# A change to a kernel

A Trainium2 kernel in raw Bass. Each change is traced through the code before it is run; then its result is given, and at the end why.

## The inputs

From the reference program:

~~~python
D_MODEL = 1024
BATCH = 1
SEQ = 512
DEPTH = 2
DEC_BATCH = 8
DEC_SEQ = 1
PAST_LEN = 2048
PAGE_SIZE = 128
MIX_HALF = D_MODEL // 2
SC_WIDTH = MIX_HALF
SC_K = 3
GLA_HEADS = 4
GLA_DV = MIX_HALF // GLA_HEADS
GLA_DK = GLA_DV // 2
GLA_RANK = 16
GLA_TAU = 16.0
GLA_CHUNK = 16
FOX_HEADS = 8
FOX_HD = MIX_HALF // FOX_HEADS
Q_BLOCK = 128
FOX_BIAS_LO = 3.0
FOX_BIAS_HI = 12.0
CF_WIDTH = MIX_HALF
CF_K = 31
D_FF = ((8 * D_MODEL + 3 * 256 - 1) // (3 * 256)) * 256
DN_ALPHA = (2 * DEPTH) ** 0.25
DN_BETA = (8 * DEPTH) ** -0.25
EPS = 1e-5
AB_SPLITS = (SC_WIDTH, SC_WIDTH, SC_WIDTH, GLA_HEADS * GLA_DK, GLA_HEADS * GLA_DK, GLA_HEADS * GLA_DV, GLA_HEADS * GLA_DV, GLA_RANK)
CD_SPLITS = (FOX_HEADS * FOX_HD, FOX_HEADS * FOX_HD, FOX_HEADS * FOX_HD, FOX_HEADS, CF_WIDTH, CF_WIDTH)
F32 = jnp.float32
kernel_name = 'hybrid_conv_gla_fox_conformer_step'
~~~

The reference program's inputs, by name, type and shape:

~~~text
x_prompt: float32 [1, 512, 1024]
x_sample: float32 [8, 1, 1024]
state_conv_a: float32 [8, 2, 512]
state_gla: float32 [8, 4, 64, 128]
cache_k: float32 [160, 128, 8, 64]
cache_v: float32 [160, 128, 8, 64]
cache_logf: float32 [160, 128, 8]
state_conv_d: float32 [8, 30, 512]
page_table: int32 [8, 16]
ab_w_in: float32 [1024, 3088]
ab_conv_w: float32 [3, 512]
gla_w_gate2: float32 [16, 256]
gla_b_gate: float32 [256]
gla_norm_g: float32 [128]
ab_w_out: float32 [1024, 1024]
cd_w_in: float32 [1024, 2568]
fox_b_f: float32 [8]
cf_conv_w: float32 [31, 512]
cf_conv_b: float32 [512]
cf_ln_g: float32 [512]
cf_ln_b: float32 [512]
cd_w_out: float32 [1024, 1024]
ffn_w_in: float32 [2, 1024, 5632]
ffn_w_out: float32 [2, 2816, 1024]
ln_g: float32 [2, 2, 1024]
ln_b: float32 [2, 2, 1024]
~~~

## The kernel

This version passes the check below. Parts that the changes do not touch are left out, as marked.

~~~python
from contextlib import ExitStack
import numpy as np
import concourse.bass as bass
from concourse import mybir
F32 = mybir.dt.float32
F32R = mybir.dt.float32r
BF16 = mybir.dt.bfloat16
I32 = mybir.dt.int32
ALU = mybir.AluOpType
ACT = mybir.ActivationFunctionType
AX = mybir.AxisListType.X
P = 128
D = 1024
KD = D // P
TP = 512
TS = 8
T = TP + TS
HT = T // 2
# ... lines 19 to 39 left out
TILES_CD = 20
AB_V, AB_Q, AB_K, AB_CG, AB_HV, AB_BG, AB_G = 0, 4, 6, 8, 12, 16, 20
CD_Q, CD_K, CD_V, CD_GATE, CD_A = 0, 4, 8, 12, 16
CD_GROUPS = (CD_Q, CD_GATE, CD_A, CD_K, CD_V)
STEPS = 16
TAPS_BESIDE = {(2, 1): 3, (2, 2): 4, (2, 3): 4, (3, 0): 2, (3, 1): 2, (3, 2): 2, (3, 3): 6,
               (4, 0): 5, (4, 1): 6, (4, 2): 5, (4, 3): 4}
STEP_TAPS = (4, 5, 7, 6, 7, 6, 7, 6, 7, 7, 6, 7, 6, 0, 0, 0)
CONV_AT = 13
# ... lines 49 to 58 left out
def bass_hybrid_step(nc, A, O):
    with ExitStack() as ctx:
# ... lines 61 to 65 left out
        TB = T * 4
# ... lines 67 to 92 left out
        rstd = keep("rstd", [P, T])
# ... lines 94 to 101 left out
        small_c = keep("small_c", [P, 64])
# ... lines 103 to 107 left out
        eps_c = keep("eps_c", [P, 1])
# ... lines 109 to 111 left out
        ident = con[:, 0:128]
        ones = con[:, 128:256]
# ... lines 114 to 122 left out
        gate_t = keep("gate_t", [P, T])
        hid_t = keep("hid_t", [P, T])
        assert base + small[0] <= nc.sbuf_usable_end, (base + small[0], nc.sbuf_usable_end)
        sq = at("sq", [P, KD, T], o_z + 12 * TB)
# ... lines 127 to 153 left out
        pj2 = at("pj2", [P, TILES_CD, T], o_z)
# ... lines 155 to 162 left out
        squares_d = at("squares_d", [P, 4, T], o_z + CD_A * TB)
# ... lines 164 to 187 left out
        ps = ctx.enter_context(nc.psum_tensor("ps", [P, 8, 512], F32))
# ... lines 189 to 198 left out
        acc_free = [sem(f"acc_free{i}") for i in range(2)]
# ... lines 200 to 205 left out
        ln_added = sem("ln_added")
        ln_middle = sem("ln_middle")
        ln_squared = sem("ln_squared")
        ln_sum = sem("ln_sum")
        ln_centered = sem("ln_centered")
        ln_sq = sem("ln_sq")
        ln_var = sem("ln_var")
        ln_veps = sem("ln_veps")
        ln_std = sem("ln_std")
        ln_scaled = sem("ln_scaled")
        ln_out = sem("ln_out")
        ln_sq_added = sem("ln_sq_added")
# ... lines 218 to 257 left out
        m_part, m_rows, r_ready, past_copied, l_copied = (
            sem(n) for n in ("m_part", "m_rows", "r_ready", "past_copied", "l_copied"))
        cv_mean, cv_centered, cv_sq, cv_var, cv_taken, cv_std, cv_scaled, cv_out = (
            sem(n) for n in ("cv_mean", "cv_centered", "cv_sq", "cv_var", "cv_taken", "cv_std", "cv_scaled", "cv_out"))
        block = ctx.enter_context(nc.Block())
        PH = {}
# ... lines 264 to 270 left out
        def halves(ap):
            return ap.rearrange("p (h n) -> p h n", h=2)
        @block.sync
        def _(sp):
# ... lines 275 to 277 left out
            def weight_slot(name, i, j, first=False):
                if not first:
                    sp.wait_ge(w_rest, PH[name][0] + 4 * i + j + 1 - RAW)
# ... lines 281 to 346 left out
            sp.wait_ge(slot_used, SPLIT + PH["cd_in"][0] + TILES_CD)
# ... lines 348 to 363 left out
        def _(act):
            own = [0]
            def link(ins):
                own[0] += 1
                ins.then_inc(act_own, 1)
                act.wait_ge(act_own, own[0])
# ... lines 370 to 413 left out
            def scaled_and_rounded(name, idx, i, j):
# ... lines 415 to 418 left out
                act.wait_ge(acc_free[m % 2], (t + m) // 2 + 2)
# ... lines 420 to 434 left out
            def halves_before_ln(name, idx, inside=None):
                s, _, t, _ = PH[name]
                at = PARAM_AT["ln_gb"] + 16 * LN_OF[idx]
                def of_tile(m):
                    act.wait_ge(acc_free[m % 2], (t + KD + m) // 2 + 2)
# ... lines 440 to 444 left out
                    nc.scalar.activation(xh[:, m, 0:T], x[:, m, :], ACT.Copy, scale=par[:, at + 2 * m:at + 2 * m + 1])\
# ... lines 446 to 457 left out
            def squares(idx, part):
                for k in range(4 * part, 4 * part + 4):
                    act.wait_ge(ln_centered, LN_BASE[idx] + k + 1)
                    nc.scalar.activation(sq[:, k, :], x[:, k, :], ACT.Square).then_inc(ln_sq, 1)
            def deviation(idx):
                act.wait_ge(ln_var, LN_OF[idx] + 1)
                nc.scalar.activation(halves(rstd[:]), ps[:, 4:6, 0:HT], ACT.Sqrt, bias=eps_c[:, 0:1], scale=1.0 / D)\
                    .then_inc(ln_std, 1)
            def scaled_row(idx, k):
                at = PARAM_AT["ln_gb"] + 16 * LN_OF[idx] + 2 * k
                act.wait_ge(ln_scaled, LN_BASE[idx] + k + 1)
                nc.scalar.activation(x[:, k, :], x[:, k, :], ACT.Identity, bias=par[:, at + 1:at + 2],
                                     scale=par[:, at:at + 1]).then_inc(ln_out, 1)
            def squares_of(idx):
                base = LN_BASE[idx]
                def after_tile(m):
                    for i in CENTERED_AT.get(m, ()):
                        act.wait_ge(ln_centered, base + i + 1)
                        if i >= 2:
                            act.wait_ge(ln_added, i - 1)
                        nc.scalar.activation((gate_t if i == 0 else hid_t)[:], x[:, CENTERED[i], :], ACT.Square).then_inc(ln_sq, 1)
                return after_tile
            def product_and_squares(name, idx):
                after_tile = squares_of(idx)
                product(name, lambda i, j: after_tile(2 * i + j // 2) if j % 2 == 1 else None, peeled=2)
            def normalise_last(idx):
# ... lines 484 to 490 stand in the diff
                m0 = 0 if name == "f0_in" else 22
                def gate(m, first=False):
                    t = gate_0 if first else gate_t
                    at = 2 if first else 0
                    act.wait_ge(gate_scaled, m0 + m + 1)
                    nc.scalar.activation(t[:], t[:], ACT.Silu, bias=wgb[:, at, 1:2]).then_inc(gate_ready, 1)
                def hidden(m, first=False):
                    act.wait_ge(hid_ready, m0 + m + 2)
                    nc.scalar.activation(hh[:, bass.ds(m, 1), :].rearrange("p o n -> p (o n)"), (up_0 if first else hid_t)[:], ACT.Copy)\
# ... lines 500 to 550 left out
            def linear_attention(i):
                if i == 0:
                    act.wait_ge(z_sum, 1)
                    for t in range(2):
                        last = nc.scalar.activation(halves(zpre[:, t, :]), ps[:, 4 + 2 * t:6 + 2 * t, 0:HT], ACT.Identity,
                                                    bias=par[:, PARAM_AT["b_gate"] + t:PARAM_AT["b_gate"] + t + 1])
# ... lines 557 to 559 left out
                    nc.scalar.activation(zexp[:], zexp[:], ACT.Ln, bias=1.0).then_inc(z_log, 1)
# ... lines 561 to 571 left out
                elif i == 5:
                    for j in range(2):
                        act.wait_ge(acc_free[j], TILES_AB // 2 + 1)
# ... lines 575 to 605 left out
            def outputs_of(two):
# ... lines 607 to 613 left out
                cols = slice(256 * two, 256 * two + 256)
                nc.scalar.activation(rms_sq[:, :, cols], gla_o[:, :, cols], ACT.Square).then_inc(rms_squared, 1)
# ... lines 616 to 619 left out
            def heads_beside(j):
                if j == 0:
                    outputs_of(0)
                elif j == 1:
                    outputs_of(1)
                    act.wait_ge(token_sum, 1)
                    nc.scalar.activation(rms_sq[:, :, TP:T], ps[:, 4, 32:32 + 4 * TS].rearrange("p (h b) -> p h b", h=4),
                                         ACT.Sqrt, bias=eps_c[:, 0:1], scale=1.0 / P).then_inc(rms_std, 1)
# ... lines 628 to 636 left out
            def forget_logits(h):
                act.wait_ge(f_sum, 2 * h + 2)
                nc.scalar.activation(frow[0][:, HT * h:HT * h + HT], ps[:, 4, 0:HT], ACT.Identity,
                                     bias=par_of("b_f", 1)).then_inc(f_read, 1)
# ... lines 641 to 643 left out
            def forget_gates():
# ... lines 645 to 647 left out
                nc.scalar.activation(frow[2][:], frow[1][:], ACT.Ln, bias=1.0).then_inc(f_log, 1)
            def shifted(i, j, done, func=ACT.Identity):
                act.wait_ge(cd_scaled, done + 1)
                dst = pj2[:, CD_GROUPS[i] + j, :]
                nc.scalar.activation(dst, dst, func, bias=wgb[:, 4 * i + j, 1:2]).then_inc(cd_done, 1)
# ... lines 653 to 691 left out
            def exps(n):
# ... lines 693 to 696 left out
                for h2 in range(2):
                    last = nc.scalar.activation(prob[:, b, h2, 0:w], ps[:, h2, 0:w], ACT.Exp, bias=tiny[:, 2 * b + h2:2 * b + h2 + 1],
                                                accum_out=tiny[:, 4 + 2 * b + h2:5 + 2 * b + h2])
                last.then_inc(exp_done, 1)
            def probabilities(n):
                w, b = P * (n % 4 + 1), n % 2
                act.wait_ge(r_ready, n + 1)
                for h2 in range(2):
                    last = nc.scalar.activation(prob[:, b, h2, 0:w], prob[:, b, h2, 0:w], ACT.Copy,
                                                scale=tiny[:, 8 + 2 * b + h2:9 + 2 * b + h2])
                last.then_inc(p_ready, 1)
            def turned_copy(n):
                w = P * (n % 4 + 1)
                act.wait_ge(p_turned, n + 1)
                if n >= 2:
                    act.wait_ge(pv_done, n - 1)
                nc.scalar.activation(prob_t[:, n % 2, :, 0:w], ps[:, 2:4, 0:w], ACT.Copy).then_inc(pt_copied, 1)
            def conv_squares(h):
                if h == 0:
                    act.wait_ge(conv_sent, 16)
                act.wait_ge(cv_centered, h + 1)
                nc.scalar.activation(squares_d[:, :, HT * h:HT * h + HT], pj2[:, CD_GATE:CD_GATE + 4, HT * h:HT * h + HT], ACT.Square)\
                    .then_inc(cv_sq, 1)
            def conv_deviation():
                act.wait_ge(cv_taken, 2)
                nc.scalar.activation(rstd[:], rstd[:], ACT.Sqrt, bias=eps_c[:, 0:1]).then_inc(cv_std, 1)
            def conv_out():
                g, b = par_of("cf_g", 4), par_of("cf_lb", 4)
                for k in range(4):
                    act.wait_ge(cv_scaled, k + 1)
                    nc.scalar.activation(pj2[:, CD_GATE + k, :], pj2[:, CD_GATE + k, :], ACT.Silu,
                                         bias=b[:, k:k + 1], scale=g[:, k:k + 1]).then_inc(cv_out, 1)
            value_tokens(0)
            value_tokens(1)
# ... lines 731 to 747 stand in the diff
            def conv_norm(j):
                if j == 0:
                    conv_deviation()
                elif j == 1:
                    conv_out()
                elif j == 2:
                    for k in range(4):
                        act.wait_ge(cv_out, k + 1)
                        split_rows(conv_hi, pj2[:, CD_GATE + k, :], k)
            halves_before_ln("cd_out", 3, conv_norm)
            act.wait_ge(out_sent, 16 * OUT_CD)
            gated("f1_in", 3)
            product_and_squares("f1_out", 4)
            normalise_last(4)
        @block.gpsimd
        def _(pool):
# ... lines 764 to 767 left out
            def next_rest(name, i, j, last):
                s = PH[name][0]
# ... lines 770 to 775 left out
            def product(name, tile=None, peeled=1, behind=None):
                n = PH[name][1] // 4
# ... lines 778 to 817 left out
            def squares_added(name, idx):
                base = LN_BASE[idx]
                def after_tile(m):
                    for i in CENTERED_AT.get(m, ()):
                        if 1 <= i < KD - 1:
                            pool.wait_ge(ln_sq, base + i + 1)
                            if i > 1:
                                pool.wait_ge(ln_added, i - 1)
                            nc.gpsimd.tensor_tensor(gate_t[:], gate_t[:], hid_t[:], ALU.add).then_inc(ln_added, 1)
                product(name, lambda i, j: after_tile(2 * i + j // 2) if j % 2 == 1 else None, peeled=2)
            nc.gpsimd.memset(eps_c[:], EPS).then_inc(setup, 1)
# ... lines 829 to 879 left out
            nc.gpsimd.tensor_tensor(pj2[:, U:U + 4, TP:T], prod_d[:, :, :, 0], par_of("cf_b", 4)[:, :, None].to_broadcast([P, 4, TS]),
                                    ALU.add).then_inc(d_sampled, 1)
# ... lines 882 to 885 left out
            pool.dma_start(O["kt"], pj2[:, CD_K:CD_K + 4, :]).then_inc(out_sent, 16)
            pool.dma_start(O["vt"], pj2[:, CD_V:CD_V + 4, :]).then_inc(out_sent, 16)
# ... lines 888 to 895 left out
        def _(pe):
# ... lines 897 to 903 left out
            cd_rows = (rows_of(fox_hi) + rows_of(conv_hi), rows_of(fox_lo) + rows_of(conv_lo))
# ... lines 905 to 910 left out
            def product(name, split=None, idx=None, ln=None, rows=x_rows, order=range(KD), behind_tile=None, behind_body=None,
# ... lines 912 to 915 left out
                def body(i, first_slots=False, behind=None):
                    for j in range(4):
# ... lines 918 to 923 left out
                        if name in BLOCKS:
                            par2, tile, first, lastk = j // 2, t // 2 + i, j % 2 == 0, j % 2 == 1
                            if first:
                                pe.wait_ge(acc_free[par2], tile + 1)
# ... lines 928 to 933 left out
                        else:
                            pe.wait_ge(acc_free[j % 2], t // 2 + i * 2 + j // 2 + 1)
                            out = [ps[:, 2 * (j % 2) + h, 0:end - HT if h else HT] for h in range(2)]
                            for nth, k in enumerate(order):
                                if first_weights and k == 4:
                                    pe.wait_ge(w_first_lo, 2)
                                if first_slots and j == 0:
                                    if ln is not None and k == 0:
                                        pe.wait_ge(gb_split, LN_OF[ln] + 1)
# ... lines 943 to 968 left out
                if idx is not None:
# ... lines 970 to 974 left out
                    for h in range(2):
                        mm = nc.tensor.matmul(ps[:, 4 + h, 0:HT], ones, rstd[:, HT * h:HT * h + HT], start=True, stop=True)
# ... lines 977 to 980 left out
            def product_halves(name, split, rows, first, behind=None):
                s, _, t, _ = PH[name]
                hi, lo = rows
                for half in range(2):
                    for j in range(4):
                        pe.wait_ge(w_rest, s + 4 * half + j + 1)
                        for t2 in range(2):
                            m = KD * half + 2 * j + t2
                            pe.wait_ge(acc_free[t2], (t + m) // 2 + 1)
                            out = [ps[:, 2 * t2 + h, 0:HT] for h in range(2)]
                            for k in range(4):
                                if j == 0 and t2 == 0:
                                    pe.wait_ge(x_split, split + 4 * half + k + 1)
                                mm = three(out, j % 2, 4 * (first ^ half) + k, 4 * t2 + k, hi, lo, k == 0, k == 3)
                            mm.then_inc(slot_used if t2 else half_done, 1)
                            if half == 0 and behind:
                                behind(2 * j + t2)
            def mean_sums(idx):
                j = LN_OF[idx]
                pe.wait_ge(ln_part, j + 1)
                for h in range(2):
                    nc.tensor.matmul(ps[:, 6 + h, 0:HT], ones, rstd[:, HT * h:HT * h + HT], start=True, stop=False)
                for h in range(2):
                    mm = nc.tensor.matmul(ps[:, 6 + h, 0:HT], ones, x[:, KD - 1, HT * h:HT * h + HT], start=False, stop=True)
# ... lines 1005 to 1027 stand in the diff
                if l >= 2:
                    pe.wait_ge(lv_kept, l - 1)
                for u in range(GC * 4):
                    h2, hp, c = u % 2, u // 2 % 2, u // 4
                    r0, place = 64 * h2, 2 * c + hp
# ... lines 1033 to 1048 left out
            def linear_attention(i):
# ... lines 1050 to 1057 left out
                elif i == 1:
                    pe.wait_ge(z_log, 1)
                    for j in range(2):
                        pe.wait_ge(acc_free[j], 2 + 1)
                    for c in range(GC):
                        for h in range(4):
                            mm = nc.tensor.transpose(ps[:, 4 + c, P * h:P * h + P], pj[:, AB_V + h, P * c:P * c + P], ident)
                    mm.then_inc(v_turned, 1)
                elif i == 2:
                    pe.wait_ge(v_tok, 1)
                    for h in range(4):
                        mm = nc.tensor.transpose(ps[0:NB, 7, P * h:P * h + P], pj[:, AB_V + h, TP:T], ident)
# ... lines 1070 to 1158 left out
            def sums_of(two):
# ... lines 1160 to 1164 left out
                for c in range(2):
                    for h in range(4):
                        t = P * (2 * two + c)
                        mm = nc.tensor.matmul(ps[:, 4 + 2 * two, 4 * c + h:4 * c + h + 1], rms_sq[:, h, t:t + P], ones[:, 0:1],
                                              start=True, stop=True)
                mm.then_inc(token_sum, 1)
            def roots_cast(two):
                pe.wait_ge(root_ready, two + 1)
                for c in range(2):
                    for h in range(4):
                        at_ = 8 * two + 4 * c + h
                        place = 256 * (h % 2) + P * c
                        mm = nc.tensor.matmul(ps[:, 4 + 2 * two + h // 2, place:place + P], small_c[:, at_:at_ + 1].to_broadcast([P, P]), ident,
# ... lines 1178 to 1195 left out
            product_halves("ab_out", KD, ab_rows, 0, heads_behind)
# ... lines 1197 to 1214 left out
            def turn_scores(part):
                pe.wait_ge(ks_copied, part + 1)
                pe.wait_ge(s_ready_all, part)
                for s in range(4):
                    mm = nc.tensor.transpose(ps[:, 6, P * s:P * s + P], score_rows[:, P * s:P * s + P], ident)
# ... lines 1220 to 1226 stand in the diff
                        if b == 1:
                            pe.wait_ge(decay_ready, 1)
                        if b == 5:
# ... lines 1230 to 1237 stand in the diff
                            mm = nc.tensor.matmul(ps[32 * g:32 * g + 32, 5 + 2 * (b // 4), P * s:P * s + P],
                                                  q_wide[:, two, 32 * pair:32 * pair + 32], pages[:, s, g, P * pair:P * pair + P],
                                                  start=first and s == 0 and pair == 0, stop=last and s == 3 and pair == 3)
                    mm.then_inc(pages_free, 1)
                if (i, j) == (1, 1):
                    pe.wait_ge(later_in, 1)
                    pe.wait_ge(ln_centered, LN_BASE[1] + KD)
                    for h in range(2):
# ... lines 1246 to 1248 left out
                        mm = nc.tensor.matmul(out, ones, lf_later[:, 8 * h:8 * h + 8, :].rearrange("p g n -> p (g n)"),
# ... lines 1250 to 1261 left out
            def self_scores():
                pe.wait_ge(self_in, 2)
                nc.tensor.matmul(ps[0:1, 4, 0:64], ones[:, 0:1], small_a[:], start=True, stop=False)
                nc.tensor.matmul(ps[0:1, 4, 0:64], ones[0:8, 0:1], small_b[0:8, :], start=False, stop=True).then_inc(self_sum, 1)
            def maxima_turned(part, bank):
                pe.wait_ge(m_part, part + 1)
                nc.tensor.transpose(ps[0:32, bank, P:2 * P], small_a[:, 32 * part:32 * part + 32], ident).then_inc(m_rows, 1)
            def maxima_cast(part, bank):
                pe.wait_ge(m_diag, part + 1)
                nc.tensor.matmul(ps[:, bank, 256:288], ones[0:32, :], small_b[0:32, 0:32], start=True, stop=True).then_inc(m_cast, 1)
            def cached_sums():
                pe.wait_ge(l_part, 1)
                nc.tensor.matmul(ps[:, 6, 0:64], ones, small_c[:], start=True, stop=True)
                nc.tensor.matmul(ps[:, 6, 64:128], ones[0:1, :], s_all[0:1, :, :, PAGES].rearrange("p b h -> p (b h)"),
                                 start=True, stop=True).then_inc(l_sum, 1)
            product("cd_in", split=3 * KD, ln=1, behind_tile=key_slots)
            def values_turned(c):
                if c == 0:
                    pe.wait_ge(acc_free[1], PH["cd_in"][2] // 2 + 10 + 1)
# ... lines 1281 to 1285 left out
                for h in range(4):
                    mm = nc.tensor.transpose(ps[:, (2, 3, 4, 2)[c], P * h:P * h + P], pj2[:, CD_V + h, P * c:P * c + P], ident)
                mm.then_inc(v_turned, 1)
            def scores(n):
                pair, tt = n // 4, n % 4
                w = P * (tt + 1)
                if n == 0:
                    pe.wait_ge(acc_free[0], PH["cd_in"][2] // 2 + 10 + 1)
# ... lines 1294 to 1297 left out
                for h2 in range(2):
                    r0 = 64 * h2
                    nc.tensor.matmul(ps[:, h2, 0:w], pj2[r0:r0 + 64, CD_Q + pair, P * tt:P * tt + P],
                                     pj2[r0:r0 + 64, CD_K + pair, 0:w], start=True, stop=False)
# ... lines 1302 to 1308 left out
            def turned(n):
                pe.wait_ge(p_ready, n + 1)
                if n == 0:
                    pe.wait_ge(v_tok, 5)
                else:
                    pe.wait_ge(pt_copied, n)
                for h2 in range(2):
                    for c in range(n % 4 + 1):
                        mm = nc.tensor.transpose(ps[:, 2 + h2, P * c:P * c + P], prob[:, n % 2, h2, P * c:P * c + P], ident)
                mm.then_inc(p_turned, 1)
            def outputs(n):
                pair, tt = n // 4, n % 4
                pe.wait_ge(pt_copied, n + 1)
                if tt == 0 and pair > 0:
                    pe.wait_ge(o_evac, pair)
                for c in range(tt + 1):
                    for h2 in range(2):
                        r0 = 64 * h2
                        mm = nc.tensor.matmul(ps[r0:r0 + 64, 4, P * tt:P * tt + P], vtok2[:, c, P * pair + r0:P * pair + r0 + 64],
                                              prob_t[:, n % 2, h2, P * c:P * c + P], start=c == 0, stop=c == tt)
                mm.then_inc(pv_done, 1)
# ... lines 1330 to 1344 left out
                                          batch_of, start=True, stop=True)
                mm.then_inc(pv_all, 1)
            def conv_mean(h):
                if h == 0:
                    pe.wait_ge(d_tap, 4 * CF_TAPS)
# ... lines 1350 to 1367 stand in the diff
            for c in range(4):
                values_turned(c)
            for n in range(STEPS):
                if n < STEPS - 1:
                    scores(n + 1)
                if n == 0:
                    maxima_turned(1, 6)
                elif n == 1:
# ... lines 1376 to 1409 stand in the diff
                                          ident[:, row:row + behind - t], start=True, stop=True)
                mm.then_inc(root_cast, 1)
            product("f1_out", idx=4)
            sums(4)
# ... lines 1414 to 1416 left out
        def _(dve):
            own = [0]
            V = nc.vector
            def link(ins):
                own[0] += 1
                ins.then_inc(dve_own, 1)
                dve.wait_ge(dve_own, own[0])
            for free in (acc_free[0], acc_free[1], hid_ready):
# ... lines 1425 to 1427 left out
            def copy_tile(name, dst, m, j):
                dve.wait_ge(slot_used, m + (SPLIT + PH[name][0] + 1))
                V.tensor_copy(dst[:, bass.ds(m, 1), :].rearrange("p o (h n) -> p (o h) n", h=2), acc(j))\
                    .then_inc(acc_free[j % 2], 1)
# ... lines 1432 to 1435 left out
            def residual_and_center(name, idx):
                s, slots, t, tiles = PH[name]
                base = LN_BASE[idx]
                done = 0
                for m in range(tiles):
                    dve.wait_ge(slot_used, SPLIT + s + (m + 1) * slots // tiles)
                    V.scalar_tensor_tensor(out=halves(x[:, m, :]), in0=halves(x[:, m, :]), scalar=ALPHA, in1=acc(m),
                                           op0=ALU.mult, op1=ALU.add).then_inc(acc_free[m % 2], 1)
                    if m > 0:
                        dve.wait_ge(acc_free[m % 2], (t + m) // 2 + 2)
                    if m == 1:
                        dve.wait_ge(acc_free[0], t // 2 + 2)
                        link(V.tensor_tensor(rstd[:], x[:, 0, :], x[:, 1, :], ALU.add))
                    elif m == 2:
                        V.tensor_tensor(rstd[:], rstd[:], x[:, 2, :], ALU.add).then_inc(ln_first, 1)
                    elif m == 4:
                        dve.wait_ge(acc_free[1], (t + 3) // 2 + 2)
                        dve.wait_ge(ln_guess, 1)
                    if m >= 4:
                        first = done
                        while done < (3, 5, 7, 8)[m - 4]:
                            k = CENTERED[done]
                            V.scalar_tensor_tensor(out=halves(x[:, k, :]), in0=ps[:, 4:6, 0:HT], scalar=-1.0 / (P * GUESS),
                                                   in1=halves(x[:, k, :]), op0=ALU.mult, op1=ALU.add).then_inc(ln_centered, 1)
# ... lines 1460 to 1471 left out
            def residual(name, idx):
# ... lines 1473 to 1475 left out
                for m in range(tiles):
                    dve.wait_ge(slot_used, SPLIT + s + (m + 1) * slots // tiles)
                    V.scalar_tensor_tensor(out=halves(x[:, m, :]), in0=halves(x[:, m, :]), scalar=ALPHA, in1=acc(m),
                                           op0=ALU.mult, op1=ALU.add).then_inc(acc_free[m % 2], 1)
                    if 0 < m < KD - 1:
                        dve.wait_ge(acc_free[m % 2], (t + m) // 2 + 2)
                        link(V.tensor_tensor(rstd[:], x[:, 0, :] if m == 1 else rstd[:], x[:, m, :], ALU.add))
                        if m == KD - 2:
                            dve.sem_inc(ln_part, 1)
                    if m == 0:
                        dve.wait_ge(gb_hi, LN_OF[idx] + 1)
# ... lines 1487 to 1491 left out
            def of_half(name, half, m):
                s, _, t, _ = PH[name]
# ... lines 1494 to 1498 left out
            def first_half(name, m):
                of_half(name, 0, m)
                V.scalar_tensor_tensor(out=halves(x[:, m, :]), in0=halves(x[:, m, :]), scalar=ALPHA, in1=acc(m),
                                       op0=ALU.mult, op1=ALU.add).then_inc(acc_free[m % 2], 1)
            def second_halves(name, idx):
                s, _, t, _ = PH[name]
                at = PARAM_AT["ln_gb"] + 16 * LN_OF[idx]
                hi = {0: 2, 1: 3, 3: 5}[idx] * KD
                for m in range(KD):
                    of_half(name, 1, m)
                    dve.wait_ge(acc_free[m % 2], (t + KD + m) // 2 + 1)
                    V.tensor_tensor(halves(x[:, m, :]), halves(x[:, m, :]), acc(m), ALU.add).then_inc(acc_free[m % 2], 1)
                    if 0 < m < KD - 1:
                        dve.wait_ge(acc_free[m % 2], (t + KD + m) // 2 + 2)
                        link(V.tensor_tensor(rstd[:], x[:, 0, :] if m == 1 else rstd[:], x[:, m, :], ALU.add))
                        if m == KD - 2:
                            dve.sem_inc(ln_part, 1)
                    if m == 0:
                        dve.wait_ge(gb_hi, LN_OF[idx] + 1)
# ... lines 1518 to 1522 left out
            def mean_of_rows(idx):
                dve.wait_ge(ln_sum, LN_OF[idx] + 1)
                link(V.tensor_scalar(halves(mean[:]), ps[:, 6:8, 0:HT], 1.0 / D, None, ALU.mult))
            def center(idx, ks):
                for k in ks:
                    V.scalar_tensor_tensor(out=halves(x[:, k, :]), in0=ps[:, 6:8, 0:HT], scalar=-1.0 / D,
                                           in1=halves(x[:, k, :]), op0=ALU.mult, op1=ALU.add).then_inc(ln_centered, 1)
# ... lines 1530 to 1537 stand in the diff
            def scale_row(idx, k):
                V.tensor_tensor(x[:, k, :], x[:, k, :], rstd[:], ALU.mult).then_inc(ln_scaled, 1)
            def mean_taken(dst, j, at, copied, count):
                V.tensor_copy(wgb[:, at, :], ps[:, 2 * j + 1, HT:HT + 2]).then_inc(wgb_ready, 1)
                dve.wait_ge(wgb_ready, copied)
                V.scalar_tensor_tensor(out=halves(dst), in0=halves(mean[:]), scalar=wgb[:, at, 0:1], in1=acc(j),
                                       op0=ALU.mult, op1=ALU.subtract).then_inc(acc_free[j], 1)
                dve.wait_ge(acc_free[j], count)
            def scaled(dst):
# ... lines 1547 to 1572 stand in the diff
                    V.tensor_tensor(xl[:, k, 0:T], src(k), xh[:, k, 0:T].bitcast(F32), ALU.subtract).then_inc(x_split, 1)
            def x_rows(k):
                return x[:, k, :]
            def hidden(name, idx):
                s, _, t, _ = PH[name]
# ... lines 1578 to 1590 left out
                def product_of(m, up, gate, at):
                    dve.wait_ge(gate_ready, m + (m0 + 1))
                    V.scalar_tensor_tensor(out=up[:], in0=up[:], scalar=wgb[:, at, 1:2], in1=gate[:], op0=ALU.add, op1=ALU.mult)\
                        .then_inc(hid_ready, 1)
                def pair(m, row=None):
                    gate_taken(m, gate_t, 0)
                    gate_of_rows(m, gate_t)
                    if row is not None:
                        scale_row(idx, row)
                    dve.wait_ge(hid_split, m + (m0 + 1))
                    up_taken(m, hid_t, 1)
                    up_of_rows(m, hid_t)
                    product_of(m, hid_t, gate_t, 1)
                mean_of_rows(idx)
                center(idx, range(0, 4))
                gate_taken(0, gate_0, 2)
                center(idx, range(4, KD))
                up_taken(0, up_0, 3)
                add_squares(idx)
                gate_taken(1, gate_t, 0)
# ... lines 1611 to 1614 left out
                up_taken(1, hid_t, 1)
                product_of(0, up_0, gate_0, 3)
                gate_of_rows(1, gate_t)
                up_of_rows(1, hid_t)
                product_of(1, hid_t, gate_t, 1)
# ... lines 1620 to 1633 left out
            V.tensor_copy(halves(r_t[:]), ps[0:16, 4:6, 0:HT]).then_inc(r_copied, 1)
# ... lines 1635 to 1645 left out
            dve.wait_ge(acc_free[0], 4 + 1)
            dve.wait_ge(acc_free[1], 4 + 1)
# ... lines 1648 to 1729 left out
            def sample_states():
                dve.wait_ge(sam_decayed, 1)
                dve.wait_ge(vb_used, 2)
                V.tensor_tensor(gla_s0[:], gla_s0[:], gla_kv[:], ALU.add).then_inc(sam_state, 1)
# ... lines 1734 to 1744 left out
            for i in range(2, 6):
                for j in range(4):
# ... lines 1747 to 1749 left out
                    elif (i, j) == (4, 0):
                        dve.wait_ge(acc_free[1], 16 // 2 + 1)
# ... lines 1752 to 1759 left out
                    elif (i, j) == (5, 1):
                        conv_a(3)
                        dve.wait_ge(acc_free[1], 20 // 2 + 1)
# ... lines 1763 to 1813 left out
            def roots_of(two):
                dve.wait_ge(rms_std, two + 2)
                V.reciprocal(small_c[:, 8 * two:8 * two + 8], small_c[:, 8 * two:8 * two + 8]).then_inc(root_ready, 1)
# ... lines 1817 to 1852 left out
            def taken(m):
                dve.wait_ge(slot_used, m + (SPLIT + PH["cd_in"][0] + 1))
# ... lines 1855 to 1858 left out
                V.scalar_tensor_tensor(out=halves(tile_of(m)), in0=halves(mean[:]), scalar=wgb[:, m, 0:1], in1=acc(m),
                                       op0=ALU.mult, op1=ALU.subtract).then_inc(acc_free[m % 2], 1)
            def of_rows(m):
                dst = tile_of(m)
                dve.wait_ge(acc_free[m % 2], m // 2 + (CD0 + 2))
# ... lines 1864 to 1930 left out
            def add_decay(part):
                dve.wait_ge(kt_done, part + 1)
                four = slice(4 * part, 4 * part + 4)
                V.tensor_tensor(s_all[:, four, :, 0:PAGES].rearrange("p b h g -> p (b h) g"),
                                ps[:, 6, :].rearrange("p (g c) -> p c g", c=32),
                                decay[:, four].rearrange("p b h g -> p (b h) g"), ALU.add).then_inc(s_ready_all, 1)
# ... lines 1937 to 1951 left out
            def taps(count, tiles):
                for _ in range(count):
                    t = min(range(tiles), key=lambda t: (tapped[t], t))
                    j = tapped[t]
                    if j == CF_TAPS:
                        return
                    out = pj2[:, CD_GATE + t, 0:TP]
                    if j == 0:
                        ins = V.tensor_scalar(out, upad[:, t, 0:TP], wd[:, t, 0:1], par_of("cf_b", 4)[:, t:t + 1], ALU.mult, ALU.add)
                    else:
                        dve.wait_ge(d_tap, tap_of[t])
                        ins = V.scalar_tensor_tensor(out=out, in0=upad[:, t, j:j + TP], scalar=wd[:, t, j:j + 1], in1=out,
                                                     op0=ALU.mult, op1=ALU.add)
                    ins.then_inc(d_tap, 1)
                    taps_issued[0] += 1
                    tapped[t], tap_of[t] = j + 1, taps_issued[0]
# ... lines 1968 to 1971 left out
            def maxima_diagonal(part, bank):
                dve.wait_ge(m_rows, part + 1)
                link(V.tensor_reduce(small_c[0:32, 0:1], ps[0:32, bank, P:2 * P], AX, ALU.max))
                V.tensor_scalar(small_b[0:32, 0:32], ident[0:32, 0:32], small_c[0:32, 0:1], None, ALU.mult).then_inc(m_diag, 1)
# ... lines 1976 to 1988 left out
            for i in range(1, 5):
                for j in range(4):
# ... lines 1991 to 2021 left out
                    taps(TAPS_BESIDE.get((i, j), 0), min(4 * i + j - 7, 4))
                    if (i, j) == (3, 3):
                        dve.wait_ge(cd_done, 12)
                        V.tensor_tensor(small_a[:].rearrange("p (a b c) -> p a b c", a=4, b=NB), qblk[:],
                                        pj2[:, CD_K:CD_K + 4, TP:T][:, :, :, None].to_broadcast([P, 4, NB, 2]), ALU.mult).then_inc(self_in, 1)
# ... lines 2027 to 2029 left out
            def inverse_sum(n):
                b = n % 2 * 2
                dve.wait_ge(exp_done, n + 1)
                V.reciprocal(tiny[:, 8 + b:10 + b], tiny[:, 4 + b:6 + b]).then_inc(r_ready, 1)
            def evacuate(pair):
                dve.wait_ge(pv_done, 4 * pair + 4)
                V.tensor_copy(pj2[:, CD_Q + pair, 0:TP], ps[:, 4, :]).then_inc(o_evac, 1)
# ... lines 2037 to 2043 left out
            def keep_past(part):
                dve.wait_ge(pv_all, part + 1)
                V.tensor_copy(past[:, 16 * part:16 * part + 16].rearrange("p (b a) -> p b a", a=4),
                              ps[:, 5 + 2 * part, 0:16].rearrange("p (a b) -> p b a", a=4)).then_inc(past_copied, 1)
            def cached_parts():
                dve.wait_ge(p_all, 2)
                V.tensor_reduce(small_c[:], sa, AX, ALU.add).then_inc(l_part, 1)
            def cached_inverse():
                dve.wait_ge(l_sum, 1)
                V.reciprocal(small_d[:], ps[:, 6, 0:64])
                V.tensor_copy(self_p[:], ps[:, 6, 64:128]).then_inc(l_copied, 1)
            def cols(h):
                return slice(HT * h, HT * h + HT)
            def conv_center(h):
# ... lines 2058 to 2077 stand in the diff
                    maxima_diagonal(1, 6)
                elif n == 1:
                    shift(1, 6)
                elif n == 4:
                    cached_parts()
                elif n == 6:
                    cached_inverse()
                if n == 9:
                    keep_past(0)
                if n == 8:
# ... lines 2088 to 2102 stand in the diff
                r = slice(64 * h2, 64 * h2 + 64)
                def of(ap):
                    return ap.rearrange("p (b a c) -> p a b c", b=NB, a=4)[:, :, :, h2]
                cached = past[r, :].rearrange("p (b a) -> p a b", a=4)
                acc_o = small_a[r, 0:32].rearrange("p (a b) -> p a b", a=4)
                link(V.tensor_tensor(acc_o, of(self_p[r, :]), pj2[r, CD_V:CD_V + 4, TP:T], ALU.mult))
                link(V.tensor_tensor(acc_o, acc_o, cached, ALU.add))
                last = V.tensor_tensor(pj2[r, CD_Q:CD_Q + 4, TP:T], acc_o, of(small_d[r, :]), ALU.mult)
            last.then_inc(y_cd, 1)
            for k in range(4):
# ... lines 2113 to 2120 stand in the diff
            link(V.reciprocal(rstd[:], rstd[:]))
            first_half("cd_out", 3)
            for k in range(4):
                V.tensor_tensor(pj2[:, CD_GATE + k, :], pj2[:, CD_GATE + k, :], rstd[:], ALU.mult).then_inc(cv_scaled, 1)
            for m in range(4, KD - 1):
                first_half("cd_out", m)
            for k in range(4):
                dve.wait_ge(x_hi, 4 * KD + 5 + k)
                V.tensor_tensor(conv_lo[:, k, :], pj2[:, CD_GATE + k, :], conv_hi[:, k, :].bitcast(F32), ALU.subtract).then_inc(x_split, 1)
            first_half("cd_out", KD - 1)
            second_halves("cd_out", 3)
            hidden("f1_in", 3)
            residual_and_center("f1_out", 4)
            normalise_last(4)
LN_BASE = [0, 8, None, 16, 24]
LN_OF = [0, 1, None, 2, 3]
NEXT = {"ab_in": "ab_out", "ab_out": "f0_in", "f0_in": "f0_out", "f0_out": "cd_in", "cd_in": "cd_out",
        "cd_out": "f1_in", "f1_in": "f1_out", "f1_out": None}
HALF_BASE = {"ab_out": 0, "cd_out": 8}
# ... lines 2140 to 2254 left out
~~~

## The check

Each version is built for the chip and then run in the instruction-level simulator with its race detector on. The run must end, and the outputs must be finite and agree with the reference within bounds. A version can fail by a data race, a semaphore race, a deadlock, NaN or inf, wrong values, a read of memory that it has not written, or a refusal by the build. The simulator fills memory that was never written with NaN and refuses most reads of bytes that still belong to an earlier tile. The race detector takes semaphore waits and drains, with what follows from them, as order. Queue order serves between TensorE's matmuls and transposes, except in the row-tile case below; on another engine it does not order a compute instruction's write after an earlier compute instruction's read, whatever the distance. It also counts as data races, when nothing orders them, two engines on one PSUM bank and 32-partition quadrant, reads included; two matmuls from different row tiles of one tiling mode into one bank and quadrant; and two Pool instructions in which different Q7 cores both read or both write the same 16 partitions, the cores being counted from each operand's start partition. A wait on an engine's compute instruction covers its earlier compute instructions. Most reads of SBUF or PSUM bytes last written under another tensor's name are refused, padding included.

## Change 1, to the kernel above

~~~diff
--- before.py
+++ after.py
@@ -484,7 +484,7 @@
                 act.wait_ge(ln_sum, LN_OF[idx] + 1)
                 nc.scalar.activation(halves(rstd[:]), ps[:, 6:8, 0:HT], ACT.Square).then_inc(ln_squared, 1)
                 act.wait_ge(token_sum, 3)
-                nc.scalar.activation(small_c[:, 0:5], ps[:, 0, 0:5], ACT.Sqrt, bias=eps_c[:, 0:1], scale=1.0 / D).then_inc(ln_std, 1)
+                nc.scalar.activation(small_c[:, 0:5], ps[:, 4, 0:5], ACT.Sqrt, bias=eps_c[:, 0:1], scale=1.0 / D).then_inc(ln_std, 1)
                 for k in range(KD):
                     scaled_row(idx, k)
             def gated(name, idx):
@@ -731,17 +731,16 @@
             exps(0)
             value_tokens(2)
             value_tokens(3)
+            probabilities(0)
             for n in range(STEPS):
-                probabilities(n)
-                if n > 0:
-                    turned_copy(n - 1)
+                turned_copy(n)
                 if n < STEPS - 1:
                     exps(n + 1)
+                    probabilities(n + 1)
                 if n == 3:
                     cached_exps(1)
                 if n in (CONV_AT + 1, CONV_AT + 2):
                     conv_squares(n - CONV_AT - 1)
-            turned_copy(STEPS - 1)
             act.wait_ge(y_cd, 1)
             for k in range(4):
                 split_rows(fox_hi, pj2[:, k, :], k)
@@ -1005,23 +1004,25 @@
                 mm.then_inc(ln_sum, 1)
             def square_sums(idx):
                 pe.wait_ge(ln_sq_added, LN_OF[idx] + 1)
-                for h in range(2):
-                    mm = nc.tensor.matmul(ps[:, 4 + h, 0:HT], ones, sq[:, 0, HT * h:HT * h + HT], start=True, stop=True)
+                for r in range(2):
+                    for h in range(2):
+                        mm = nc.tensor.matmul(ps[:, 4 + h, 0:HT], ones, sq[:, r, HT * h:HT * h + HT], start=r == 0, stop=r == 1)
                 mm.then_inc(ln_var, 1)
             def sums(idx):
                 j, base = LN_OF[idx], LN_BASE[idx]
                 pe.wait_ge(ln_part, j + 1)
                 nc.tensor.matmul(ps[:, 6, 0:HT], ones, rstd[:, 0:HT], start=True, stop=False)
                 nc.tensor.matmul(ps[:, 7, 0:HT], ones, rstd[:, HT:T], start=True, stop=False)
+                pe.wait_ge(acc_free[0], PH["f1_out"][2] // 2 + 3 + 2)
+                pe.wait_ge(ln_added, 6)
+                nc.tensor.matmul(ps[:, 0, 0:HT], ones, gate_t[:, 0:HT], start=True, stop=False)
+                nc.tensor.matmul(ps[:, 1, 0:HT], ones, gate_t[:, HT:T], start=True, stop=False)
                 pe.wait_ge(ln_centered, base + KD)
                 nc.tensor.matmul(ps[:, 6, 0:HT], ones, x[:, KD - 1, 0:HT], start=False, stop=True)
                 nc.tensor.matmul(ps[:, 7, 0:HT], ones, x[:, KD - 1, HT:T], start=False, stop=True).then_inc(ln_sum, 1)
-                pe.wait_ge(ln_added, 6)
-                nc.tensor.matmul(ps[:, 4, 0:HT], ones, gate_t[:, 0:HT], start=True, stop=False)
-                nc.tensor.matmul(ps[:, 5, 0:HT], ones, gate_t[:, HT:T], start=True, stop=False)
                 pe.wait_ge(ln_sq, base + KD)
-                nc.tensor.matmul(ps[:, 4, 0:HT], ones, hid_t[:, 0:HT], start=False, stop=True)
-                nc.tensor.matmul(ps[:, 5, 0:HT], ones, hid_t[:, HT:T], start=False, stop=True).then_inc(ln_var, 1)
+                nc.tensor.matmul(ps[:, 0, 0:HT], ones, hid_t[:, 0:HT], start=False, stop=True)
+                nc.tensor.matmul(ps[:, 1, 0:HT], ones, hid_t[:, HT:T], start=False, stop=True).then_inc(ln_var, 1)
             def level_scores(l):
                 half = P >> (l + 1)
                 pe.wait_ge(lv_qk, l + 1)
@@ -1220,7 +1221,9 @@
                 mm.then_inc(kt_done, 1)
             def key_slots(i, j):
                 two, b = j // 2, 2 * i + j // 2 - 2
-                if j % 2 == 0:
+                if (i, j) == (1, 0):
+                    return
+                if j % 2 == 0 or b == 0:
                     if b == 0:
                         pe.wait_ge(ln_std, 2)
                     else:
@@ -1230,8 +1233,7 @@
                             turn_scores(0)
                     pe.wait_ge(q_staged, b + 1)
                 first, last = b % 4 == 0, b % 4 == 3
-                for h in range(2):
-                    s = 2 * (j % 2) + h
+                for s in range(4) if b == 0 else (2 * (j % 2), 2 * (j % 2) + 1):
                     pe.wait_ge(page_in[s], 64 * b + 64)
                     for pair in range(4):
                         for g in range(4):
@@ -1350,18 +1352,15 @@
                     pe.wait_ge(l_copied, 1)
                 else:
                     pe.wait_ge(d_sampled, D_SAMPLE_STEPS + 1)
-                    pe.wait_ge(cv_centered, 1)
+                    pe.wait_ge(past_copied, 1)
                 for k in range(4):
-                    mm = nc.tensor.matmul(ps[:, 6, 0:HT], ones, pj2[:, CD_GATE + k, HT * h:HT * h + HT], start=k == 0, stop=k == 3)
+                    mm = nc.tensor.matmul(ps[:, 6 - h, 0:HT], ones, pj2[:, CD_GATE + k, HT * h:HT * h + HT], start=k == 0, stop=k == 3)
                 mm.then_inc(cv_mean, 1)
             def conv_variance(h):
                 pe.wait_ge(cv_sq, h + 1)
-                if h == 0:
-                    pe.wait_ge(cv_centered, 2)
-                else:
-                    pe.wait_ge(cv_taken, 1)
+                pe.wait_ge(cv_centered, h + 1)
                 for k in range(4):
-                    mm = nc.tensor.matmul(ps[:, 6, 0:HT], ones, squares_d[:, k, HT * h:HT * h + HT], start=k == 0, stop=k == 3)
+                    mm = nc.tensor.matmul(ps[:, 6 - h, 0:HT], ones, squares_d[:, k, HT * h:HT * h + HT], start=k == 0, stop=k == 3)
                 mm.then_inc(cv_var, 1)
             scores(0)
             turn_scores(1)
@@ -1376,34 +1375,28 @@
                     maxima_cast(1, 6)
                 elif n == 5:
                     cached_sums()
+                turned(n)
                 value_slot(2 * n)
-                turned(n)
                 value_slot(2 * n + 1)
-                if n > 0:
-                    outputs(n - 1)
+                outputs(n)
                 if n == 8:
                     value_sums(0)
                 if n in (CONV_AT, CONV_AT + 1):
                     conv_mean(n - CONV_AT)
-                elif n == CONV_AT + 2:
-                    conv_variance(0)
-            outputs(STEPS - 1)
             value_sums(1)
-            def conv_sums(m):
-                if m == 0:
-                    conv_variance(1)
-            product_halves("cd_out", 4 * KD, cd_rows, 0, conv_sums)
+            conv_variance(0)
+            conv_variance(1)
+            product_halves("cd_out", 4 * KD, cd_rows, 0)
             product("f1_in", split=5 * KD, ln=3)
             def deviations_by_token():
                 pe.wait_ge(ln_veps, 1)
-                for j in range(2):
-                    pe.wait_ge(acc_free[j], PH["f1_out"][2] // 2 + 3 + 2)
                 for c in range(5):
                     t = min(P * c, T - P)
-                    mm = nc.tensor.matmul(ps[:, 0, c:c + 1], rstd[:, t:t + P], ident[:, 0:1], start=True, stop=True)
+                    mm = nc.tensor.matmul(ps[:, 4, c:c + 1], rstd[:, t:t + P], ident[:, 0:1], start=True, stop=True)
                 mm.then_inc(token_sum, 1)
             def deviations_cast():
                 pe.wait_ge(root_ready, 3)
+                pe.wait_ge(acc_free[1], PH["f1_out"][2] // 2 + 3 + 2)
                 for c, t, behind in ((0, 0, P), (1, P, 2 * P), (2, 2 * P, HT), (2, HT, 3 * P), (3, 3 * P, TP), (4, TP, T)):
                     row = t - min(P * c, T - P)
                     mm = nc.tensor.matmul(ps[:, 2 + t // HT, t % HT:t % HT + behind - t], small_c[:, 8 + c:9 + c].to_broadcast([P, P]),
@@ -1530,8 +1523,7 @@
             def add_squares(idx):
                 dve.wait_ge(ln_sq, LN_BASE[idx] + KD)
                 link(V.tensor_tensor(sq[:, 0:4, :], sq[:, 0:4, :], sq[:, 4:8, :], ALU.add))
-                link(V.tensor_tensor(sq[:, 0:2, :], sq[:, 0:2, :], sq[:, 2:4, :], ALU.add))
-                V.tensor_tensor(sq[:, 0, :], sq[:, 0, :], sq[:, 1, :], ALU.add).then_inc(ln_sq_added, 1)
+                V.tensor_tensor(sq[:, 0:2, :], sq[:, 0:2, :], sq[:, 2:4, :], ALU.add).then_inc(ln_sq_added, 1)
             def inverse_deviation(idx):
                 dve.wait_ge(ln_std, LN_OF[idx] + 1)
                 link(V.reciprocal(rstd[:], rstd[:]))
@@ -1547,26 +1539,25 @@
                 return V.scalar_tensor_tensor(out=dst, in0=dst, scalar=-1.0, in1=rstd[:], op0=ALU.mult, op1=ALU.mult)
             def normalise_last(idx):
                 base = LN_BASE[idx]
-                dve.wait_ge(ln_squared, 1)
+                dve.wait_ge(ln_sum, LN_OF[idx] + 1)
                 def center(k):
                     return V.scalar_tensor_tensor(out=halves(x[:, k, :]), in0=ps[:, 6:8, 0:HT], scalar=-1.0 / D,
                                                   in1=halves(x[:, k, :]), op0=ALU.mult, op1=ALU.add).then_inc(ln_middle, 1)
                 center(0)
+                dve.wait_ge(ln_squared, 1)
                 dve.wait_ge(ln_var, LN_OF[idx] + 1)
-                V.scalar_tensor_tensor(out=halves(rstd[:]), in0=halves(rstd[:]), scalar=-1.0 / D, in1=ps[:, 4:6, 0:HT],
+                V.scalar_tensor_tensor(out=halves(rstd[:]), in0=halves(rstd[:]), scalar=-1.0 / D, in1=ps[:, 0:2, 0:HT],
                                        op0=ALU.mult, op1=ALU.add).then_inc(ln_veps, 1)
-                for k in range(1, 4):
+                for k in range(1, 5):
                     center(k)
                 dve.wait_ge(ln_std, LN_OF[idx] + 1)
                 V.reciprocal(small_c[:, 8:13], small_c[:, 0:5]).then_inc(root_ready, 1)
-                center(4)
-                center(5)
+                for k in range(5, KD):
+                    center(k)
                 dve.wait_ge(root_cast, 3)
                 for k in range(KD):
                     dve.wait_ge(ln_middle, k + 1)
                     V.tensor_tensor(halves(x[:, k, :]), halves(x[:, k, :]), ps[:, 2:4, 0:HT], ALU.mult).then_inc(ln_scaled, 1)
-                    if k + 6 < KD:
-                        center(k + 6)
             def rest_rows(src, lo):
                 for k in range(KD):
                     dve.wait_ge(x_hi, lo + k + 1)
@@ -2058,20 +2049,19 @@
                 dve.wait_ge(cv_mean, h + 1)
                 for k in range(4):
                     row = pj2[:, CD_GATE + k, cols(h)]
-                    last = V.scalar_tensor_tensor(out=row, in0=ps[:, 6, 0:HT], scalar=-1.0 / 512, in1=row, op0=ALU.mult, op1=ALU.add)
+                    last = V.scalar_tensor_tensor(out=row, in0=ps[:, 6 - h, 0:HT], scalar=-1.0 / 512, in1=row, op0=ALU.mult, op1=ALU.add)
                 last.then_inc(cv_centered, 1)
             def conv_variance(h):
                 dve.wait_ge(cv_var, h + 1)
-                V.tensor_scalar(rstd[:, cols(h)], ps[:, 6, 0:HT], 1.0 / 512, None, ALU.mult).then_inc(cv_taken, 1)
+                V.tensor_scalar(rstd[:, cols(h)], ps[:, 6 - h, 0:HT], 1.0 / 512, None, ALU.mult).then_inc(cv_taken, 1)
             unit_max(0)
             dve.wait_ge(p_all, 1)
             for b in range(2):
                 stage_p(b)
             add_decay(1)
             maxima(1)
+            inverse_sum(0)
             for n in range(STEPS):
-                inverse_sum(n)
-                taps(min(2, STEP_TAPS[n]), 4)
                 if n < STEPS - 1:
                     unit_max(n + 1)
                 if n == 0:
@@ -2088,15 +2078,18 @@
                     mask_values(0)
                 if n >= 2 and n % 2 == 0 and n // 2 + 1 < NB:
                     stage_p(n // 2 + 1)
-                if n >= 4 and n % 4 == 1:
+                if n >= 4 and n % 4 == 0:
                     evacuate(n // 4 - 1)
-                taps(max(0, STEP_TAPS[n] - 2), 4)
+                taps(min(3, STEP_TAPS[n]), 4)
+                if n < STEPS - 1:
+                    inverse_sum(n + 1)
+                taps(max(0, STEP_TAPS[n] - 3), 4)
                 if n in (CONV_AT + 1, CONV_AT + 2):
                     conv_center(n - CONV_AT - 1)
             assert tapped == [CF_TAPS] * 4
             mask_values(1)
+            evacuate(3)
             keep_past(1)
-            evacuate(3)
             dve.wait_ge(past_copied, 2)
             dve.wait_ge(l_copied, 1)
             for h2 in range(2):
@@ -2113,8 +2106,8 @@
                 dve.wait_ge(x_hi, 4 * KD + 1 + k)
                 V.tensor_tensor(fox_lo[:, k, :], pj2[:, CD_Q + k, :], fox_hi[:, k, :].bitcast(F32), ALU.subtract).then_inc(x_split, 1)
             conv_variance(0)
+            conv_variance(1)
             first_half("cd_out", 0)
-            conv_variance(1)
             first_half("cd_out", 1)
             first_half("cd_out", 2)
             dve.wait_ge(cv_std, 1)
~~~

### Trace

1. The hunks in order.
- ScalarE `normalise_last`: the Sqrt reads `ps[:, 4, 0:5]` instead of bank 0.
- ScalarE step loop: the order becomes `turned_copy(n)`, `exps(n+1)`, `probabilities(n+1)`.
- TensorE `square_sums`: accumulates `sq[:, 0]` and `sq[:, 1]` into banks 4, 5.
- TensorE `sums`: the square sums move from banks 4, 5 to banks 0, 1, the `gate_t` part comes earlier, and a wait on `acc_free[0]` is added.
- `key_slots`: call (1,0) returns, and call (1,1) does all four `s`.
- TensorE `conv_mean`, `conv_variance`: bank `6 - h`, with waits on `past_copied` and `cv_centered`.
- TensorE step loop: `turned(n)` first, `outputs(n)` in the same step, both `conv_variance` after `value_sums(1)`.
- `deviations_by_token` writes bank 4 and loses its `acc_free` waits. `deviations_cast` gains `acc_free[1]`.
- VectorE `add_squares`: one add fewer.
- VectorE `normalise_last`: the first wait changes from `ln_squared` to `ln_sum`, `ln_squared` moves below `center(0)`, the variance is read from banks 0:2, and the centres are regrouped.
- VectorE `conv_center`, `conv_variance`: bank `6 - h`.
- VectorE step loop: `inverse_sum(n+1)` moves, `evacuate` runs at `n % 4 == 0`, taps are split 3 plus the rest.
- After the loop, `evacuate(3)` precedes `keep_past(1)`, and `conv_variance(1)` precedes `first_half`.

2. Banks 6 and 7 in the last normalisation, `idx = 4`, `LN_OF[4] + 1 = 4`.
TensorE's last matmul into bank 7 increments `ln_sum` to 4.
ScalarE runs `act.wait_ge(ln_sum, LN_OF[idx] + 1)`, then `activation(halves(rstd[:]), ps[:, 6:8, 0:HT], ACT.Square).then_inc(ln_squared, 1)`.
VectorE now runs `dve.wait_ge(ln_sum, LN_OF[idx] + 1)`, then `center(0)`, whose `in0` is `ps[:, 6:8, 0:HT]`.
Both read banks 6 and 7 on all 128 partitions, hence all four quadrants.

3. Does anything order those two reads?
- Before the change, `dve.wait_ge(ln_squared, 1)` stood ahead of `center(0)`. It now stands after it.
- ScalarE side: the only wait directly before the Square is `ln_sum`. `center(0)` increments `ln_middle`, and the only printed wait on it is VectorE's own.
- Earlier ScalarE waits cannot follow from `center(0)`. It comes after `ln_sum` = 4, which needs `ln_centered`, and anything ScalarE awaited before the Square that depended on it would have to pass through `ln_middle`.
- VectorE side: lines 1460 to 1471 end `residual_and_center` and are left out. A wait there on `ln_squared` is not shown, and the printed function itself first waits for it after `center(0)`.
On the printed lines both reads are released by the same increment and neither waits for the other. The Trainium skill, PSUM — Partial Sum Buffer, states that two engines on one bank and quadrant collide, a ScalarE read against a VectorE read included. The check counts this pair as a data race. It is unordered on every schedule.

4. The remaining centres: `center(1)` to `center(7)` follow `wait_ge(ln_squared, 1)`, so they are ordered after the Square. The counts 1 + 4 + 3 give eight `ln_middle` increments, matching waits 1 to 8.

5. Banks 0, 1 in `sums(4)`. The accumulator of even tiles is banks 0, 1. `residual_and_center` waits for tile m with `(t + m) // 2 + 2`, which for m = 6 is `t // 2 + 5`, the new wait's value. So VectorE's last read of those banks precedes the matmuls. `ln_added` reaches 6 after Pool's adds for i = 1 to 6, which closes `gate_t`. The group starts once per bank and ends on `hid_t` behind `ln_sq`. VectorE reads `ps[:, 0:2]` behind `ln_var` = 4.

6. Bank 4 in `deviations_by_token`. VectorE last reads `ps[:, 4:6]` in the centring of `residual_and_center`. `ln_veps` is incremented by a later VectorE instruction, and `pe.wait_ge(ln_veps, 1)` covers the earlier ones. ScalarE reads columns 0:5 behind `token_sum` = 3. `deviations_cast` writes banks 2, 3 behind `acc_free[1]` at `t // 2 + 5`, which is tile 7's read. No conflict here.

7. `square_sums`. After two adds, `sq[:, 0]` holds rows 0, 2, 4, 6 and `sq[:, 1]` holds rows 1, 3, 5, 7. `start=r == 0` falls once on bank 4 and once on bank 5, separate banks, so each accumulates two terms. The total equals the old one, and `ln_sq_added` sits on the last add.

8. `key_slots`. For (1,0), b = 0, and the call returns. For (1,1), b = 0, the waits `ln_std` 2 and `q_staged` 1 are taken and s runs 0 to 3, with `start` at s = 0, pair = 0. The line `mm.then_inc(pages_free, 1)` is indented at the level of the `for pair` line, so it fires per s: four times, as before. Later b keep two s per call.

9. The step loops, for cycles.
- n = 0: `exps(0)`, VectorE `inverse_sum(0)`, `probabilities(0)` gives `p_ready` = 1. TensorE runs `scores(1)`, `turned(0)`, then `turned_copy(0)` gives `pt_copied` = 1 and `outputs(0)` runs.
- `turned(1)` needs `p_ready` 2, from `probabilities(1)`, which needs `r_ready` 2. `inverse_sum(1)` comes in VectorE's trip 0 behind `exp_done` 2, and `unit_max(1)` precedes it.
- n = 4: `outputs(4)` needs `o_evac` 1. `evacuate(0)` runs in VectorE's trip 4 behind `pv_done` 4, given by `outputs(3)`. It follows `unit_max(5)`, whose `scores(5)` TensorE issues before `outputs(4)`.
- n = 15: `outputs(15)` gives `pv_done` 16, and `evacuate(3)` follows.
- `prob[:, b]` in `exps(n+1)` was last read by `turned(n-1)`, and `turned_copy(n)` has waited `p_turned` n+1.
- The bodies of `unit_max`, `value_slot`, `stage_p` and the waits of `exps` and `scores` are left out.
No cycle appears among the printed waits.

10. Taps: `min(3, s) + max(0, s - 3) = s`, so the total is unchanged. All taps are issued by trip 12, before `conv_mean(0)` at n = 13.

11. Bank 5 for h = 1. `keep_past(0)` reads `ps[:, 5, 0:16]` at trip 9 and gives `past_copied` = 1, the new wait of `conv_mean(1)` at n = 14. `value_sums(1)` feeds `keep_past(1)`, which reads bank 7. What `value_slot` touches in PSUM is left out.
`conv_center(0)` reads bank 6 at trip 14 and `conv_center(1)` reads bank 5 at trip 15, each behind `cv_mean`. TensorE's `conv_variance(h)` overwrites bank `6 - h` behind `cv_centered` h+1, and VectorE reads it behind `cv_var`. The dropped waits `cv_centered` 1 and `cv_taken` 1 guarded only the shared bank 6.

12. Cycle through `conv_variance(1)` on TensorE? It needs `cv_sq` 2, which ScalarE gives in trip 15 behind `cv_centered` 2, before `act.wait_ge(y_cd, 1)`. `product_halves` then waits for `x_split`, which VectorE gives before its own `conv_variance(0)`. The chain runs forward only.

13. Weighing. Steps 4 to 12 close on printed waits, with some helper bodies unseen. Step 3 does not close: `center(0)` on VectorE and the Square on ScalarE read banks 6 and 7 with only `ln_sum` = 4 ahead of both. That pair is unordered on every schedule, and no earlier fault shows in the printed lines. The forecast is a data race, a PSUM bank conflict in the last normalisation.

Verdict before the run: it fails with a data race (chance of passing: 4 in 100).

### Result

The version failed with a data race.

~~~text
PsumBankConflict: PSUM bank conflict (core 0): Activation READ(ps) and the earlier DVE READ(ps) both use PSUM bank 6, partitions 0-31, and nothing orders them: the earlier instruction is DVE instruction #981 and engine Activation is only synchronized with DVE instructions through #980.
Prior Instruction I-11291 : DVE TensorScalarPtr wait:S[ln_sum]>=4 out=[dt.float32@x_49_set:[[4160, 128], [1, 520]]] in=[dt.float32@ps_set+3072:[[4096, 128], [512, 2], [1, 260]], -0.0009765625, dt.float32@x_49_set:[[4160, 128], [1, 520]]] op0=AluOpType.mult reverse0=False op1=AluOpType.add reverse1=False apply_transpose=False is_tensor_scalar_addr=False is_scalar_tensor_tensor=True is_tensor_tensor_scan=False negate_second_output=False  update:S[ln_middle]++1
Current Instruction I-2764 : ACT Activation wait:S[ln_sum]>=4 out=[dt.float32@rstd_62_set:[[520, 128], [1, 520]]] in=[dt.float32@ps_set+3072:[[4096, 128], [512, 2], [1, 260]], 0, 1, 0] func=ActivationFunctionType.Square  update:S[ln_squared]++1
~~~

## Trying a fix

Step 3 found this fault: DVE #981 is `center(0)`, I-2764 is the Square, both released by `ln_sum` >= 4 on bank 6. A repair must order them; a Square wait on `ln_middle` 1 keeps the earlier centre.

~~~diff
--- before.py
+++ after.py
@@ -483,4 +483,5 @@
             def normalise_last(idx):
                 act.wait_ge(ln_sum, LN_OF[idx] + 1)
+                act.wait_ge(ln_middle, 1)
                 nc.scalar.activation(halves(rstd[:]), ps[:, 6:8, 0:HT], ACT.Square).then_inc(ln_squared, 1)
                 act.wait_ge(token_sum, 3)
~~~

The Square now starts after `center(0)` has finished, and the other centres follow `ln_squared`, so banks 6 and 7 have one reader at a time. The second `ln_middle` increment comes after the Square, hence after the new wait. `center(0)` needs only `ln_sum`, so no cycle arises. The remaining risk is a later fault in the bank 0 and bank 4 moves, whose printed waits close, or a value bound. Chance of passing: 91 in 100.

The patched version passed the check.

The run confirms that one wait orders the pair, and that no later fault in the bank 0 and bank 4 moves fails the check; the patched version was not run on a chip. The patch cures the fault and keeps `center(0)` on `ln_sum`. It gives up an early Square, which now waits for `center(0)`. The wait on `ln_squared` ahead of `center(0)`, as in the first kernel, would also order them.

## Why change 1 failed

The rule stands in the check and in the Trainium skill, PSUM — Partial Sum Buffer: two engines may not use one bank and quadrant unordered, reads included. Both reads also stand in the passing kernel, where `dve.wait_ge(ln_squared, 1)` ahead of `center(0)` ordered them.

A chip would probably be harmed too (not run). That page reports a collision error and mostly wrong data when a ScalarE read and a VectorE read overlap on one bank and quadrant, and one increment releases both here.

The trace in hindsight. Step 3 decided it. One sentence of step 12 is too broad: only the first half's `x_split` increments, from `fox_lo`, come before VectorE's `conv_variance(0)`; those that `product_halves` awaits at `half` 1, from `conv_lo`, come after both `conv_variance` calls. TensorE has issued both of its own by then, so the conclusion of step 12 stands. Step 3 rested on the left-out end of `residual_and_center`; the message shows that nothing there ordered the pair. Steps 9 and 11 rested on the unseen bodies of `unit_max`, `value_slot`, `stage_p` and the unseen waits of `exps` and `scores`. The patched version keeps those loops, bank `6 - h` and banks 0, 1 in `sums` as changed, so those doubts are settled for the check, not for the chip. The trace named no second fault, and the run showed none.

To carry over. When a wait is replaced by an earlier one so that an engine reads a PSUM result sooner, list every access that another engine makes to the same bank and quadrant, reads included, and check that waits still order each of them against the moved read. An access released by the same increment is the first to look at. A wait on another reader's semaphore may be the only thing keeping two reads apart.
